# Repacked column units of the input projection weight, with the rope-key columns and the gate-value columns projected in one matmul group

A Trainium2 kernel in raw Bass, reviewed for correctness before it was run.

## The reference

~~~python
import jax, jax.numpy as jnp
from jax import lax
import numpy as np
D_MODEL = 1024
BATCH = 1
SEQ = 512
DEPTH = 2
EPS = 1e-6
RWKV_HEADS = 8
RWKV_HEAD_DIM = 64
RWKV_DIM = RWKV_HEADS * RWKV_HEAD_DIM
DECAY_LORA = 64
AAA_LORA = 64
GATE_LORA = 160
RWKV_IN = 3 * RWKV_DIM + DECAY_LORA + AAA_LORA + GATE_LORA
GN_EPS = 64e-5
MLA_HEADS = 4
MLA_NOPE = 64
MLA_ROPE = 32
MLA_QK = MLA_NOPE + MLA_ROPE
MLA_V = 64
MLA_DIM = MLA_HEADS * MLA_V
Q_LORA = 192
KV_LORA = 128
MLA_IN = Q_LORA + KV_LORA + MLA_ROPE
ROPE_THETA = 10000.0
Q_BLOCK = 128
GMLP_GROUPS = 4
GMLP_GROUP_DIM = 64
GMLP_DIM = GMLP_GROUPS * GMLP_GROUP_DIM
CHUNK = 128
GMLP_IN = 2 * GMLP_DIM
N_IN = RWKV_IN + MLA_IN + GMLP_IN
D_MIX = RWKV_DIM + MLA_DIM + GMLP_DIM
MEM_TOKENS = 256
MEM_HEADS = 4
MEM_HEAD_DIM = 64
MEM_DIM = MEM_HEADS * MEM_HEAD_DIM
N_GROUPS = 4
EXPERTS_PER_GROUP = 8
N_EXPERTS = N_GROUPS * EXPERTS_PER_GROUP
TOP_K = 2
D_EXPERT = 512
MOE_BLOCK = 128
kernel_name = 'hybrid_rwkv7_mla_gmlp_memxattn_hmoe'
def rms_norm(x, g, eps=EPS):
    xf = x.astype(jnp.float32)
    y = xf * lax.rsqrt(jnp.mean(xf * xf, axis=-1, keepdims=True) + eps)
    return (y * g.astype(jnp.float32)).astype(x.dtype)
def token_shift(p, mu):
    prev = jnp.concatenate([jnp.zeros_like(p[:, :1]), p[:, :-1]], axis=1)
    return p + (prev - p) * mu
def rope(x, pos):
    half = x.shape[-1] // 2
    inv = ROPE_THETA ** (-jnp.arange(half, dtype=jnp.float32) * 2.0 / x.shape[-1])
    ang = pos.astype(jnp.float32)[..., None] * inv
    cos = jnp.cos(ang)[:, :, None, :]
    sin = jnp.sin(ang)[:, :, None, :]
    xf = x.astype(jnp.float32)
    x1, x2 = xf[..., :half], xf[..., half:]
    return jnp.concatenate([x1 * cos - x2 * sin, x2 * cos + x1 * sin], axis=-1).astype(x.dtype)
def rwkv7_scan(r, w, k, v, a_, b_):
    B, S, H, N = r.shape
    def step(state, inp):
        r_t, w_t, k_t, v_t, a_t, b_t = inp
        sa = jnp.einsum('bhvk,bhk->bhv', state, a_t)
        state = (state * w_t[:, :, None, :] + sa[..., None] * b_t[:, :, None, :]
                 + v_t[..., None] * k_t[:, :, None, :])
        return state, jnp.einsum('bhvk,bhk->bhv', state, r_t)
    init = jnp.zeros((B, H, N, N), jnp.float32)
    xs = tuple(jnp.moveaxis(t, 1, 0) for t in (r, w, k, v, a_, b_))
    _, ys = lax.scan(step, init, xs)
    return jnp.moveaxis(ys, 0, 1)
def rwkv7_mixer(p, w0, w_up, a0, a_up, g_up, k_k, k_a, r_k, ln_g, ln_b):
    B, S, _ = p.shape
    H, N = RWKV_HEADS, RWKV_HEAD_DIM
    r, k, v, wd, ad, gd = jnp.split(p, np.cumsum([RWKV_DIM, RWKV_DIM, RWKV_DIM, DECAY_LORA, AAA_LORA]).tolist(), axis=-1)
    f32 = jnp.float32
    w_pre = (w0 + jnp.tanh(wd) @ w_up).astype(f32)
    w_log = -jax.nn.softplus(-w_pre) - 0.5
    decay = jnp.exp(-jnp.exp(w_log))
    a = jax.nn.sigmoid((a0 + ad @ a_up).astype(f32))
    g = jax.nn.sigmoid(gd) @ g_up
    hs = lambda t: t.astype(f32).reshape(B, S, H, N)
    r, k, v, decay, a = hs(r), hs(k), hs(v), hs(decay), hs(a)
    kk = k * k_k.astype(f32).reshape(H, N)
    kk = kk / jnp.maximum(jnp.sqrt(jnp.sum(kk * kk, axis=-1, keepdims=True)), 1e-12)
    k = k * (1.0 + (a - 1.0) * k_a.astype(f32).reshape(H, N))
    y = rwkv7_scan(r, decay, k, v, -kk, kk * a)
    mean = jnp.mean(y, axis=-1, keepdims=True)
    var = jnp.mean(jnp.square(y - mean), axis=-1, keepdims=True)
    y = (y - mean) * lax.rsqrt(var + GN_EPS) * ln_g.astype(f32).reshape(H, N) + ln_b.astype(f32).reshape(H, N)
    y = y + jnp.sum(r * k * r_k.astype(f32), axis=-1, keepdims=True) * v
    return (y.reshape(B, S, RWKV_DIM) * g.astype(f32)).astype(p.dtype)
def causal_block_attention(q, k, v):
    B, S, H, Dq = q.shape
    Dv = v.shape[-1]
    nb = S // Q_BLOCK
    qb = q.reshape(B, nb, Q_BLOCK, H, Dq).transpose(1, 0, 2, 3, 4)
    k_pos = jnp.arange(S)
    scale = Dq ** -0.5
    def one(args):
        q_blk, i = args
        s = jnp.einsum('bqhd,bkhd->bhqk', q_blk, k).astype(jnp.float32) * scale
        q_pos = i * Q_BLOCK + jnp.arange(Q_BLOCK)
        s = jnp.where(k_pos[None, :] <= q_pos[:, None], s, -jnp.inf)
        pr = jax.nn.softmax(s, axis=-1).astype(v.dtype)
        return jnp.einsum('bhqk,bkhd->bqhd', pr, v)
    out = lax.map(one, (qb, jnp.arange(nb)))
    return out.transpose(1, 0, 2, 3, 4).reshape(B, S, H * Dv)
def mla_mixer(p, positions, q_norm_g, w_uq, kv_norm_g, w_ukv, q_g, k_g):
    B, S, _ = p.shape
    H = MLA_HEADS
    c_q, c_kv, k_r = jnp.split(p, [Q_LORA, Q_LORA + KV_LORA], axis=-1)
    q = (rms_norm(c_q, q_norm_g) @ w_uq).reshape(B, S, H, MLA_QK)
    kv = (rms_norm(c_kv, kv_norm_g) @ w_ukv).reshape(B, S, H, MLA_NOPE + MLA_V)
    k_nope, v = kv[..., :MLA_NOPE], kv[..., MLA_NOPE:]
    q = jnp.concatenate([q[..., :MLA_NOPE], rope(q[..., MLA_NOPE:], positions)], axis=-1)
    k_rope = jnp.broadcast_to(rope(k_r[:, :, None, :], positions), (B, S, H, MLA_ROPE))
    k = jnp.concatenate([k_nope, k_rope], axis=-1)
    q = rms_norm(q, q_g)
    k = rms_norm(k, k_g)
    return causal_block_attention(q, k, v)
def gmlp_mixer(p, v_norm_g, ws, b):
    B, S, _ = p.shape
    G, Dg = GMLP_GROUPS, GMLP_GROUP_DIM
    z = jax.nn.gelu(p)
    u, v = z[..., :GMLP_DIM], z[..., GMLP_DIM:]
    v = rms_norm(v.reshape(B, S, G, Dg), v_norm_g.reshape(G, Dg))
    v = v.reshape(B, S // CHUNK, CHUNK, G, Dg)
    ws_c = ws * jnp.tril(jnp.ones((CHUNK, CHUNK), ws.dtype))
    sv = jnp.einsum('gts,bcsgd->bctgd', ws_c, v) + b.T[None, None, :, :, None]
    return u * sv.reshape(B, S, GMLP_DIM)
def memory_cross_attention(h, mem_k, mem_v, w_q, q_g, w_o):
    B, S, _ = h.shape
    q = rms_norm((h @ w_q).reshape(B, S, MEM_HEADS, MEM_HEAD_DIM), q_g)
    s = jnp.einsum('bqhd,bkhd->bhqk', q, mem_k).astype(jnp.float32) * (MEM_HEAD_DIM ** -0.5)
    pr = jax.nn.softmax(s, axis=-1).astype(mem_v.dtype)
    o = jnp.einsum('bhqk,bkhd->bqhd', pr, mem_v).reshape(B, S, MEM_DIM)
    return o @ w_o
def grouped_expert_ffn(t, eid, gate, w1, w3, w2):
    N, D = t.shape
    M = eid.shape[0]
    E, BLK = N_EXPERTS, MOE_BLOCK
    tok = jnp.repeat(jnp.arange(N, dtype=jnp.int32), TOP_K)
    order = jnp.argsort(eid)
    s_eid, s_tok, s_gate = eid[order], tok[order], gate[order]
    counts = jnp.bincount(eid, length=E)
    offsets = jnp.cumsum(counts) - counts
    padded = ((counts + BLK - 1) // BLK) * BLK
    p_end = jnp.cumsum(padded)
    p_off = p_end - padded
    dest = p_off[s_eid] + (jnp.arange(M) - offsets[s_eid])
    n_blocks = (M + E * (BLK - 1) + BLK - 1) // BLK
    P = n_blocks * BLK
    row_tok = jnp.full((P,), N, jnp.int32).at[dest].set(s_tok)
    row_gate = jnp.zeros((P,), gate.dtype).at[dest].set(s_gate)
    blk_e = jnp.minimum(jnp.searchsorted(p_end, jnp.arange(n_blocks) * BLK, side='right'), E - 1)
    t_pad = jnp.concatenate([t, jnp.zeros((1, D), t.dtype)], axis=0)
    def one(args):
        rows, e = args
        xb = t_pad[rows]
        hb = jax.nn.silu(xb @ w1[e]) * (xb @ w3[e])
        return hb @ w2[e]
    yb = lax.map(one, (row_tok.reshape(n_blocks, BLK), blk_e)).reshape(P, D)
    yb = yb * row_gate[:, None]
    return jax.ops.segment_sum(yb, row_tok, num_segments=N + 1)[:N]
def hierarchical_moe(h, w_group, b_group, w_expert, b_expert, w1, w3, w2):
    B, S, D = h.shape
    N = B * S
    t = h.reshape(N, D)
    g_prob = jax.nn.softmax((t @ w_group).astype(jnp.float32) + b_group.astype(jnp.float32), axis=-1)
    g_idx = jnp.argmax(g_prob, axis=-1)
    g_w = jnp.take_along_axis(g_prob, g_idx[:, None], axis=-1)[:, 0]
    e_logits = ((t @ w_expert).astype(jnp.float32) + b_expert.astype(jnp.float32)).reshape(N, N_GROUPS, EXPERTS_PER_GROUP)
    e_logits = jnp.take_along_axis(e_logits, g_idx[:, None, None], axis=1)[:, 0]
    e_prob = jax.nn.softmax(e_logits, axis=-1)
    top_p, top_i = lax.top_k(e_prob, TOP_K)
    gate = g_w[:, None] * top_p / jnp.sum(top_p, axis=-1, keepdims=True)
    eid = (g_idx[:, None] * EXPERTS_PER_GROUP + top_i).astype(jnp.int32)
    y = grouped_expert_ffn(t, eid.reshape(-1), gate.reshape(-1), w1, w3, w2)
    return y.reshape(B, S, D).astype(h.dtype)
def setup_inputs(seed: int = 0) -> dict:
    key = jax.random.key(seed)
    ks = jax.random.split(key, 41)
    nrm = lambda k, shape, s: jax.random.normal(k, shape, jnp.float32) * s
    gain = lambda k, shape: 1.0 + 0.05 * jax.random.normal(k, shape, jnp.float32)
    L = DEPTH
    positions = (jax.random.randint(ks[2], (BATCH, 1), 0, 4096)
                 + jnp.arange(SEQ, dtype=jnp.int32)[None, :]).astype(jnp.int32)
    return {
        'x': nrm(ks[0], (BATCH, SEQ, D_MODEL), 1.0),
        'mem': nrm(ks[1], (BATCH, MEM_TOKENS, D_MODEL), 1.0),
        'positions': positions,
        'norm_mix_g': gain(ks[3], (L, D_MODEL)),
        'w_in': nrm(ks[4], (L, D_MODEL, N_IN), D_MODEL ** -0.5),
        'shift_mu': jax.random.uniform(ks[5], (L, RWKV_IN), jnp.float32),
        'rwkv_w0': -0.5 + nrm(ks[6], (L, RWKV_DIM), 0.5),
        'rwkv_w_up': nrm(ks[7], (L, DECAY_LORA, RWKV_DIM), 0.5 * DECAY_LORA ** -0.5),
        'rwkv_a0': nrm(ks[8], (L, RWKV_DIM), 0.1),
        'rwkv_a_up': nrm(ks[9], (L, AAA_LORA, RWKV_DIM), 0.5 * AAA_LORA ** -0.5),
        'rwkv_g_up': nrm(ks[10], (L, GATE_LORA, RWKV_DIM), GATE_LORA ** -0.5),
        'rwkv_k_k': 0.85 + nrm(ks[11], (L, RWKV_DIM), 0.05),
        'rwkv_k_a': gain(ks[12], (L, RWKV_DIM)),
        'rwkv_r_k': nrm(ks[13], (L, RWKV_HEADS, RWKV_HEAD_DIM), 0.1),
        'rwkv_ln_g': gain(ks[14], (L, RWKV_DIM)),
        'rwkv_ln_b': nrm(ks[15], (L, RWKV_DIM), 0.02),
        'mla_q_norm_g': gain(ks[16], (L, Q_LORA)),
        'mla_w_uq': nrm(ks[17], (L, Q_LORA, MLA_HEADS * MLA_QK), Q_LORA ** -0.5),
        'mla_kv_norm_g': gain(ks[18], (L, KV_LORA)),
        'mla_w_ukv': nrm(ks[19], (L, KV_LORA, MLA_HEADS * (MLA_NOPE + MLA_V)), KV_LORA ** -0.5),
        'mla_q_g': gain(ks[20], (L, MLA_QK)),
        'mla_k_g': gain(ks[21], (L, MLA_QK)),
        'gmlp_v_norm_g': gain(ks[22], (L, GMLP_DIM)),
        'gmlp_ws': nrm(ks[23], (L, GMLP_GROUPS, CHUNK, CHUNK), CHUNK ** -0.5),
        'gmlp_b': gain(ks[24], (L, GMLP_GROUPS, CHUNK)),
        'w_out': nrm(ks[25], (L, D_MIX, D_MODEL), D_MIX ** -0.5),
        'mem_norm_g': gain(ks[26], (D_MODEL,)),
        'mem_w_kv': nrm(ks[27], (D_MODEL, 2 * MEM_DIM), D_MODEL ** -0.5),
        'mem_k_g': gain(ks[28], (MEM_HEAD_DIM,)),
        'norm_mem_g': gain(ks[29], (L, D_MODEL)),
        'mem_w_q': nrm(ks[30], (L, D_MODEL, MEM_DIM), D_MODEL ** -0.5),
        'mem_q_g': gain(ks[31], (L, MEM_HEAD_DIM)),
        'mem_w_o': nrm(ks[32], (L, MEM_DIM, D_MODEL), MEM_DIM ** -0.5),
        'norm_ffn_g': gain(ks[33], (L, D_MODEL)),
        'moe_w_group': nrm(ks[34], (L, D_MODEL, N_GROUPS), D_MODEL ** -0.5),
        'moe_b_group': nrm(ks[35], (L, N_GROUPS), 0.01),
        'moe_w_expert': nrm(ks[36], (L, D_MODEL, N_EXPERTS), D_MODEL ** -0.5),
        'moe_b_expert': nrm(ks[37], (L, N_EXPERTS), 0.01),
        'moe_w1': nrm(ks[38], (L, N_EXPERTS, D_MODEL, D_EXPERT), D_MODEL ** -0.5),
        'moe_w3': nrm(ks[39], (L, N_EXPERTS, D_MODEL, D_EXPERT), D_MODEL ** -0.5),
        'moe_w2': nrm(ks[40], (L, N_EXPERTS, D_EXPERT, D_MODEL), D_EXPERT ** -0.5),
    }
def reference(x, mem, positions, norm_mix_g, w_in, shift_mu, rwkv_w0, rwkv_w_up, rwkv_a0, rwkv_a_up,
              rwkv_g_up, rwkv_k_k, rwkv_k_a, rwkv_r_k, rwkv_ln_g, rwkv_ln_b, mla_q_norm_g, mla_w_uq,
              mla_kv_norm_g, mla_w_ukv, mla_q_g, mla_k_g, gmlp_v_norm_g, gmlp_ws, gmlp_b, w_out,
              mem_norm_g, mem_w_kv, mem_k_g, norm_mem_g, mem_w_q, mem_q_g, mem_w_o, norm_ffn_g,
              moe_w_group, moe_b_group, moe_w_expert, moe_b_expert, moe_w1, moe_w3, moe_w2):
    B, S, _ = x.shape
    M = mem.shape[1]
    mkv = (rms_norm(mem, mem_norm_g) @ mem_w_kv).reshape(B, M, 2, MEM_HEADS, MEM_HEAD_DIM)
    mem_k = rms_norm(mkv[:, :, 0], mem_k_g)
    mem_v = mkv[:, :, 1]
    for l in range(DEPTH):
        h = rms_norm(x, norm_mix_g[l])
        proj = h @ w_in[l]
        p_r, p_m, p_g = jnp.split(proj, [RWKV_IN, RWKV_IN + MLA_IN], axis=-1)
        o_r = rwkv7_mixer(token_shift(p_r, shift_mu[l]), rwkv_w0[l], rwkv_w_up[l], rwkv_a0[l], rwkv_a_up[l],
                          rwkv_g_up[l], rwkv_k_k[l], rwkv_k_a[l], rwkv_r_k[l], rwkv_ln_g[l], rwkv_ln_b[l])
        o_m = mla_mixer(p_m, positions, mla_q_norm_g[l], mla_w_uq[l], mla_kv_norm_g[l], mla_w_ukv[l],
                        mla_q_g[l], mla_k_g[l])
        o_g = gmlp_mixer(p_g, gmlp_v_norm_g[l], gmlp_ws[l], gmlp_b[l])
        x = x + jnp.concatenate([o_r, o_m, o_g], axis=-1) @ w_out[l]
        h = rms_norm(x, norm_mem_g[l])
        x = x + memory_cross_attention(h, mem_k, mem_v, mem_w_q[l], mem_q_g[l], mem_w_o[l])
        h = rms_norm(x, norm_ffn_g[l])
        x = x + hierarchical_moe(h, moe_w_group[l], moe_b_group[l], moe_w_expert[l], moe_b_expert[l],
                                 moe_w1[l], moe_w3[l], moe_w2[l])
    return x
_drawn_inputs = setup_inputs
def setup_inputs(seed=0):
    import zlib
    import numpy as np
    out = dict(_drawn_inputs(seed))
    spreads = {}
    factors = {'rwkv_k_k': 3.087,
     'mla_q_norm_g': 3.313,
     'mla_q_g': 2.731,
     'norm_mem_g': 3.492,
     'mem_q_g': 3.064,
     'moe_b_group': 6.072}
    for name, (base, spread) in spreads.items():
        noise = np.random.default_rng([zlib.crc32(name.encode()), seed]).standard_normal(out[name].shape)
        drawn = base * np.exp(spread * noise) if base else spread * noise
        out[name] = __import__('jax').numpy.asarray(drawn.astype(out[name].dtype))
    for name, factor in factors.items():
        out[name] = (out[name] * factor).astype(out[name].dtype)
    return out
~~~

## The kernel before

This version passed the check below.

Parts that the change does not touch are left out, as marked.

~~~python
import numpy as np
import concourse.bass as bass
from concourse import mybir
from contextlib import ExitStack
F32 = mybir.dt.float32
I32 = mybir.dt.int32
ALU = mybir.AluOpType
ACT = mybir.ActivationFunctionType
AX = mybir.AxisListType.X
P = 128
DEPTH, SEQ, D = 2, 512, 1024
NT = SEQ // P
KD = D // P
MEM = 256
RC = 4
RH, RN = 8, 64
HEADS = 4
QK, NOPE, HALF = 96, 64, 16
NG, NE, EPG = 4, 32, 8
DE = 512
HM = DE // P
CAP = 64
EPS, GN_EPS = 1e-6, 64e-5
HALF_DECAY = 0.5 * float(np.exp(-0.5))
BIG = 1e30
PI = float(np.pi)
UNIT_COLS = [(0, 512), (512, 512), (1024, 512), (1536, 480), (2016, 416), (2432, 256)]
TILE = [(P * j, P, j // 4, True) for j in range(15)] + [(1920, 96, 3, False), (2016, P, 4, False),
                                                        (2176, P, 4, False), (2304, P, 4, False)]
TILE_ORDER = [12, 13, 14, 15, 4, 5, 6, 7, 0, 1, 2, 3, 8, 9, 10, 11, 16, 17, 18]
KR_COL, GV_COL = 2144, 2432
COLS = {}
_at = 0
for _name, _n in [("g_mix", 8), ("g_mem", 8), ("g_ffn", 8), ("mu", 15), ("w0", 4), ("a0", 4), ("k_k", 4),
                  ("k_a", 4), ("r_k", 4), ("ln_g", 4), ("ln_b", 4), ("cq_g", 2), ("ckv_g", 1), ("q_g", 1),
                  ("k_g", 1), ("gv_g", 2), ("xq_g", 1)]:
    COLS[_name] = _at
    _at += _n
NCOL = _at
class Chain:
    def __init__(self, sem):
        self.sem, self.n = sem, 0
    def on(self, eng):
        def step(ins):
            self.n += 1
            ins.then_inc(self.sem, 1)
            eng.wait_ge(self.sem, self.n)
        return step
def build(nc, xT_d, memT_d, pos_d, inv_d, colp_d, memcol_d, w_in_d, lora_d, gup_d, gup2_d, wuq_d, wukv_d, wsT_d,
          gb_d, w_out_d, wkv_d, wm_d, wr_d, br_d, we_d, out_d):
    ctx = ExitStack()
    with ctx:
        ys_d = nc.dram_tensor("expert_rows", (NE * CAP, D), F32, kind="Internal").ap()
        def sb(name, shape, dt=F32):
            return ctx.enter_context(nc.sbuf_tensor(name, shape, dt))
        stage = []
        held = [ExitStack()]
        def sem(name):
            stage.append(held[0].enter_context(nc.semaphore(name)))
            return stage[-1]
        def clear(some):
            nums = sorted(x.num for x in some)
            first = nums[0]
            for a, b in zip(nums, nums[1:] + [None]):
                if b != a + 1:
                    nc.sync.sem_clear(range(first, a + 1))
                    first = b
        def end_stage():
            clear(stage)
            nc.all_engine_barrier()
            held[0].close()
            stage.clear()
            held[0] = ExitStack()
        s_ygs = [ctx.enter_context(nc.semaphore(f"rows_gathered{i}")) for i in range(NT)]
        layer_sems = []
        def layer_sem(name):
            layer_sems.append(ctx.enter_context(nc.semaphore(name)))
            return layer_sems[-1]
        B = [ctx.enter_context(nc.psum_tensor(f"bank{i}", [P, 512], F32)) for i in range(8)]
        xT = sb("xT", [P, KD, SEQ])
        hT = sb("hT", [P, KD, SEQ])
        ring = sb("ring", [P, 6, 4096])
        arena = sb("arena", [P, 10880])
        ident = sb("ident", [P, P])
# ... lines 85 to 111 left out
        ST = sb("ST", [P, RC, RN])
# ... lines 113 to 124 left out
        kr = arena[:, 10752:10880].rearrange("p (i n) -> p i n", i=NT)
        def ring_view(unit, first, n):
            return ring[:, unit, first:first + n]
        def fours(ap):
            return ap.rearrange("p (c t) -> p c t", c=RC)
# ... lines 130 to 144 left out
        vch, ach, gch = Chain(s_vc), Chain(s_ac), Chain(s_gp)
        memx = ring[:, 1, 0:2048].rearrange("p (k t) -> p k t", k=KD)
        memh = ring[:, 1, 2048:4096].rearrange("p (k t) -> p k t", k=KD)
        wkv = ring[:, 2, :].rearrange("p (k n) -> p k n", k=KD)
        memcol = small[:, 600:609]
        with nc.Block() as block:
# ... lines 151 to 301 left out
        with nc.Fori(0, DEPTH) as layer:
# ... lines 303 to 307 left out
                        eng.wait_ge(s_or, grown + k + 1)
                    if n0 or k >= 2:
                        eng.wait_ge(s_sqd, n0 * KD + k - 1)
                    eng.activation(sqb[:, k % 2, :], xT[:, k, :], ACT.Square).then_inc(s_sq, 1)
                eng.activation(small[:, 628:629], epsc[:, 0:1], ACT.Sqrt)
            def norm_add(eng, n0, k, sqb, acc):
                eng.wait_ge(s_sq, n0 * KD + k + 1)
                if k:
                    eng.wait_ge(s_sqd, n0 * KD + k)
                    eng.tensor_tensor(acc, acc, sqb[:, k % 2, :], ALU.add).then_inc(s_sqd, 1)
                else:
                    eng.tensor_copy(acc, sqb[:, 0, :]).then_inc(s_sqd, 1)
            def norm_mean(eng, n0, acc):
                eng.wait_ge(s_sqd, (n0 + 1) * KD)
                for i in range(NT):
                    last = nc.tensor.matmul(B[7][:, i:i + 1], acc[:, i * P:(i + 1) * P], ones_mean[:, 0:1],
                                            start=True, stop=True)
                last.then_inc(s_nm, 1)
            def norm_root(eng, n0):
                eng.wait_ge(s_nm, n0 + 1)
                eng.activation(rs4, B[7][:, 0:NT], ACT.Sqrt, bias=epsc[:, 0:1]).then_inc(s_rt, 1)
            def norm_spread(eng, n0):
                eng.wait_ge(s_rr, n0 + 1)
                for i in range(NT):
                    last = nc.tensor.transpose(B[4][:, i * P:(i + 1) * P],
                                               rs4[:, i:i + 1].to_broadcast([P, P]), ident[:, :])
                last.then_inc(s_rb, 1)
            def norm_scale(eng, n0, gain):
                eng.wait_ge(s_rt, n0 + 1)
                eng.reciprocal(rs4, rs4).then_inc(s_rr, 1)
                eng.wait_ge(s_rb, n0 + 1)
                for k in range(KD):
                    eng.scalar_tensor_tensor(out=hT[:, k, :], in0=xT[:, k, :], scalar=col(gain, k), in1=B[4][:, :],
                                             op0=ALU.mult, op1=ALU.mult).then_inc(s_h, 1)
            def head_sums(bank, j, src, weight):
                return nc.tensor.matmul(bank[:, 2 * j:2 * j + 2], src, weight.rearrange("p (e n) -> p e n", e=2)
                                        [:, :, 0], start=True, stop=True)
            def head_spread(out, src):
                for e in range(2):
                    last = nc.tensor.matmul(out[RN * e:RN * (e + 1), :], src[:, e:e + 1].to_broadcast([P, RN]),
                                            ident[:, :], start=True, stop=True)
                return last
            s_win = [sem(f"w_in_loaded{c}") for c in range(6)]
            s_col = sem("columns_loaded")
            s_pj, s_pad, s_sh = sem("proj_done"), sem("proj_copied"), sem("proj_shifted")
            nrm_sq = arena[:, 8704:9728].rearrange("p (a t) -> p a t", a=2)
            nrm_acc = arena[:, 9728:10240]
            shd = nrm_acc
            ins_units = [ring[:, c, 0:KD * w].rearrange("p (k n) -> p k n", k=KD) for c, (_, w) in
                         enumerate(UNIT_COLS)]
            dest = {12: lora, 13: gd, 14: t14, 15: cq2, 16: ckv, 17: uT[:, 0, :], 18: uT[:, 1, :]}
            for c in range(RC):
                dest[c], dest[4 + c], dest[8 + c] = rT[:, c, :], kT[:, c, :], vT[:, c, :]
            NPAR = 7
            with nc.Block() as block:
                @block.sync
                def _(eng):
                    eng.dma_start(colp[:, :], colp_d[lay].rearrange("a p n -> p (a n)")).then_inc(s_col, 16)
                    for c in (3, 1, 0, 2, 4, 5):
                        c0, w = UNIT_COLS[c]
                        eng.dma_start(ring[:, c, 0:KD * w], w_in_d[lay, :, KD * c0:KD * (c0 + w)].rearrange("a p n -> p (a n)")
                                      ).then_inc(s_win[c], 16)
                    eng.dma_start(lora_w[:, :], lora_d[lay].rearrange("a p n -> p (a n)")).then_inc(s_par, 16)
                    eng.dma_start(gup_w[:, :], gup_d[lay].rearrange("a p n -> p (a n)")).then_inc(s_par, 16)
                    eng.dma_start(gup2_w[:, :], gup2_d[lay].rearrange("a p n -> p (a n)")).then_inc(s_par, 16)
                    eng.dma_start(wuq[:, :, :], wuq_d[lay].rearrange("a p k n -> p (a k) n")).then_inc(s_par, 16)
                    eng.dma_start(wukv[:, :], wukv_d[lay].rearrange("a p n -> p (a n)")).then_inc(s_par, 16)
                    eng.dma_start(wr[:, :, :], wr_d[lay].rearrange("a p k n -> p (a k) n")).then_inc(s_par, 16)
                    eng.dma_start(brb[:, :], br_d[lay].broadcast_to([P, NG + NE])).then_inc(s_par, 16)
                    eng.wait_ge(s_par, 16 * NPAR)
                @block.gpsimd
                def _(eng):
                    eng.memset(shp[:, :, 0:1], 0.0).then_inc(s_gp, 1)
                    gch.n += 1
                @block.scalar
                def _(eng):
                    norm_squares(eng, 0, nrm_sq)
                    norm_root(eng, 0)
                    for n, j in enumerate(TILE_ORDER):
                        c0, w, unit, shifted = TILE[j]
                        eng.wait_ge(s_pj, n + 1)
                        if shifted:
                            m = sum(TILE[x][3] for x in TILE_ORDER[:n])
                            if m >= 2:
                                eng.wait_ge(s_sh, m - 1)
                            eng.activation(shp[:, m % 2, 1:SEQ + 1], B[n % 4][:, :], ACT.Copy).then_inc(s_pad, 1)
                        else:
                            eng.activation(dest[j][0:w, :], B[n % 4][0:w, :], ACT.Copy).then_inc(s_pad, 1)
                    n0 = len(TILE_ORDER)
                    eng.wait_ge(s_sh, 15)
                    for i in range(NT):
                        eng.wait_ge(s_pj, n0 + i + 1)
                        eng.activation(gv[:, i, :], B[(n0 + i) % 4][:, 0:256], ACT.Copy)
                        eng.activation(kr[:, i, :], B[(n0 + i) % 4][:, 256:288], ACT.Copy).then_inc(s_pad, 1)
                @block.vector
                def _(eng):
                    v = vch.on(eng)
                    eng.wait_ge(s_col, 16)
                    for k in range(KD):
                        norm_add(eng, 0, k, nrm_sq, nrm_acc)
                    norm_scale(eng, 0, "g_mix")
                    eng.wait_ge(s_gp, 1)
                    m = 0
                    for n, j in enumerate(TILE_ORDER):
                        if not TILE[j][3]:
                            continue
                        eng.wait_ge(s_pad, n + 1)
                        v(eng.tensor_tensor(shd[:, :], shp[:, m % 2, 0:SEQ], shp[:, m % 2, 1:SEQ + 1],
                                            ALU.subtract))
                        eng.scalar_tensor_tensor(out=dest[j], in0=shd[:, :], scalar=col("mu", j),
                                                 in1=shp[:, m % 2, 1:SEQ + 1], op0=ALU.mult,
                                                 op1=ALU.add).then_inc(s_sh, 1)
                        m += 1
                        eng.wait_ge(s_sh, m)
                @block.tensor
                def _(eng):
                    norm_mean(eng, 0, nrm_acc)
                    norm_spread(eng, 0)
                    for n, j in enumerate(TILE_ORDER):
                        c0, w, unit, _s = TILE[j]
                        u0 = c0 - UNIT_COLS[unit][0]
                        eng.wait_ge(s_win[unit], 16)
                        if n >= 4:
                            eng.wait_ge(s_pad, n - 3)
                        for k in range(KD):
                            if n == 0:
                                eng.wait_ge(s_h, k + 1)
                            last = nc.tensor.matmul(B[n % 4][0:w, :], ins_units[unit][:, k, u0:u0 + w], hT[:, k, :],
                                                    start=k == 0, stop=k == KD - 1)
                        last.then_inc(s_pj, 1)
                    n0 = len(TILE_ORDER)
                    eng.wait_ge(s_win[5], 16)
                    for i in range(NT):
                        n = n0 + i
                        eng.wait_ge(s_pad, n - 3)
                        for o, w, unit, u0 in ((256, 32, 4, KR_COL - UNIT_COLS[4][0]), (0, 256, 5, 0)):
                            for k in range(KD):
                                last = nc.tensor.matmul(B[n % 4][:, o:o + w], hT[:, k, i * P:(i + 1) * P],
                                                        ins_units[unit][:, k, u0:u0 + w], start=k == 0,
                                                        stop=k == KD - 1)
                        last.then_inc(s_pj, 1)
            X1, X2, X3, X4, X5, X6 = [fours(ring_view(i // 2, 2048 * (i % 2), 2048)) for i in range(6)]
            AT = fours(hT[:, 4:8, :].rearrange("p c t -> p (c t)"))
            BT = fours(ring_view(5, 0, 2048))
            bonus = fours(hT[:, 0:4, :].rearrange("p c t -> p (c t)"))
            mid = small[:, 0:16].rearrange("p (c n) -> p c n", c=RC)
            lastr = small[:, 16:32].rearrange("p (c n) -> p c n", c=RC)
            fexp = small[:, 32:44].rearrange("p (c n) -> p c n", c=RC)
            sg2 = small[0:32, 64:576]
            s_b1, s_b2, s_b3 = sem("kk_squared"), sem("kk_summed"), sem("kk_floored")
            s_b4, s_b5 = sem("kk_root"), sem("lora_tanh")
            s_b6, s_b7, s_b8 = sem("kk_factors"), sem("kk_factors_spread"), sem("gate_tanh")
            hf = small[:, 576:608]
            s_wp, s_ap, s_th, s_ta = sem("decay_lora"), sem("a_lora"), sem("decay_tanh"), sem("a_tanh")
            s_cr, s_ex, s_bp, s_bs, s_el = (sem("cum_ready"), sem("decay_exps"), sem("bonus_product"),
                                            sem("bonus_summed"), sem("elementwise_done"))
            def flat(ap):
                return ap.rearrange("p c t -> p (c t)")
            def chunks(ap):
                return ap.rearrange("p c (n t) -> p (c n) t", t=P)
            with nc.Block() as block:
                @block.scalar
                def _(eng):
                    a = ach.on(eng)
                    eng.activation(half0[:, 0:8], colp[:, COLS["w0"]:COLS["w0"] + 8], ACT.Copy, scale=0.5)
                    a(eng.activation(lora[0:64, :], lora[0:64, :], ACT.Tanh))
                    eng.sem_inc(s_b5, 1)
                    for c in range(RC):
                        eng.wait_ge(s_ap, c + 1)
                        eng.activation(X4[:, c, :], B[c][:, :], ACT.Tanh, scale=0.5,
                                       bias=half0[:, 4 + c:5 + c]).then_inc(s_ta, 1)
                    for c in range(RC):
                        eng.wait_ge(s_wp, c + 1)
                        eng.activation(X3[:, c, :], B[4 + c][:, :], ACT.Tanh, scale=0.5,
                                       bias=half0[:, c:c + 1]).then_inc(s_th, 1)
                    eng.wait_ge(s_b1, 4)
                    a(eng.activation(flat(X2), flat(X1), ACT.Square))
                    eng.sem_inc(s_b2, 1)
                    eng.activation(gd, gd, ACT.Tanh, scale=0.5)
                    a(eng.activation(sg2, t14[0:32, :], ACT.Tanh, scale=0.5))
                    eng.sem_inc(s_b8, 1)
                    eng.wait_ge(s_b3, 1)
                    eng.activation(hf, hf, ACT.Sqrt).then_inc(s_b4, 1)
                    eng.wait_ge(s_cr, 1)
                    eng.activation(flat(X6), flat(X6), ACT.Exp).then_inc(s_ex, 1)
                    eng.activation(flat(X3), flat(X5), ACT.Exp).then_inc(s_ex, 1)
                    eng.activation(fexp, fexp, ACT.Exp).then_inc(s_ex, 1)
                    eng.wait_ge(s_cr, 2)
# ... lines 496 to 551 left out
                def _(eng):
# ... lines 553 to 571 left out
                    for c in range(RC):
                        eng.wait_ge(s_bp, c + 1)
                        nc.tensor.matmul(B[4 + c][:, :], head_sum[:, :], X4[:, c, :], start=True,
                                         stop=True).then_inc(s_bs, 1)
            big = [ring[:, n, :].rearrange("p (h m t) -> p h m t", h=RH, m=4) for n in range(2)]
            XL = [ring_view(2, 1024 * n, 1024).rearrange("p (h t) -> p h t", h=RH) for n in range(2)]
            XU = [ring_view(2, 2048 + 1024 * n, 1024).rearrange("p (h t) -> p h t", h=RH) for n in range(2)]
# ... lines 579 to 600 left out
            with nc.Block() as block:
                @block.tensor
                def _(eng):
                    def outputs(n):
                        s, tok = n % 2, slice(n * P, (n + 1) * P)
                        for c in range(RC):
                            o = slice(c * P, (c + 1) * P)
                            if n:
                                nc.tensor.matmul(B[6 + s][:, o], STb[s][:, c, :], rT[:, c, tok], start=True,
                                                 stop=False)
                            for m, Z in ((3, fours(Vt[s])), (2, fours(flat(Um)))):
                                for e in range(2):
# ... lines 613 to 617 left out
                    for n0 in (0, 2):
                        flips, levels = 24 * (n0 // 2), 24 * (n0 // 2)
                        for s in range(2):
                            n = n0 + s
                            tok = slice(n * P, (n + 1) * P)
                            for q, src in enumerate((vT, BT, kT)):
                                i = 3 * n + q
                                if i >= 2:
# ... lines 626 to 633 left out
                            for h in range(RH):
# ... lines 635 to 640 left out
                                k_, r_ = kT[rows, h // 2, tok], rT[rows, h // 2, tok]
                                for m, (lt, rt) in enumerate(((a_, b_), (k_, a_), (b_, r_), (k_, r_))):
                                    last = nc.tensor.matmul(bank[:, m * P:(m + 1) * P], lt, rt, start=True, stop=True)
                                last.then_inc(s_g4, 1)
# ... lines 645 to 814 left out
            with nc.Block() as block:
                @block.tensor
                def _(eng):
# ... lines 818 to 826 left out
                    for c in range(RC):
# ... lines 828 to 830 left out
                        last.then_inc(s_gn7, 1)
                        nc.tensor.matmul(B[c][:, :], gup_w[:, c * P:(c + 1) * P], gd, start=True, stop=False)
                        nc.tensor.matmul(B[c][:, :], gup2_w[:, c * P:(c + 1) * P], sg2, start=False,
                                         stop=True).then_inc(s_gg, 1)
                @block.scalar
# ... lines 836 to 843 left out
                def _(eng):
# ... lines 845 to 848 left out
                    for c in range(RC):
# ... lines 850 to 857 left out
                        eng.wait_ge(s_gg, c + 1)
                        v(eng.tensor_tensor(hT[:, c, :], X2[:, c, :], B[c][:, :], ALU.mult))
            end_stage()
            q_sb = ring_view(0, 0, 1536).rearrange("p (i h n) -> p i h n", i=NT, h=HEADS)
# ... lines 862 to 865 left out
            PT = [ring_view(2, 2048 * z, 2048).rearrange("p (j q) -> p j q", j=NT) for z in range(2)]
# ... lines 867 to 890 left out
            s_gw, s_gb = sem("gmlp_w_loaded"), sem("gmlp_b_loaded")
            w_out = ring[:, 3:5, :].rearrange("p u (k n) -> p (u k) n", k=4)
            wmq = ring_view(5, 0, 2048).rearrange("p (k n) -> p k n", k=KD)
            wmo = ring_view(5, 2048, 2048).rearrange("p (k n) -> p k n", k=2)
            SC = float(QK) ** -0.5
# ... lines 896 to 903 left out
            def mla_out(eng, h):
                rows = slice(64 * (h % 2), 64 * (h % 2) + 64)
                eng.wait_ge(s_pv, h + 1)
                eng.activation(hT[rows, 4 + h // 2, :], B[4 + h % 2][rows, :], ACT.Copy).then_inc(s_oc, 1)
            def norm_probs(eng, v, n):
                w = (n % NT + 1) * P
# ... lines 910 to 930 left out
            with nc.Block() as block:
                @block.sync
                def _(eng):
# ... lines 934 to 938 left out
                    for z in range(2):
                        eng.dma_start(ring[:, 3 + z, :], w_out_d[lay, :, 4096 * z:4096 * z + 4096].rearrange("a p n -> p (a n)")
                                      ).then_inc(s_wo[z], 16)
                    eng.dma_start(ring[:, 5, :], wm_d[lay].rearrange("a p n -> p (a n)")).then_inc(s_wm, 16)
                @block.gpsimd
                def _(eng):
# ... lines 945 to 954 left out
                def _(eng):
# ... lines 956 to 976 left out
                    eng.activation(gsq, gv.rearrange("p i (g n) -> p (i g) n", n=RN), ACT.Square).then_inc(s_gq, 1)
                    for z, src in enumerate((q_sb, k_sb)):
                        eng.wait_ge(s_r0, z + 1)
                        if z:
# ... lines 981 to 1009 left out
                def _(eng):
                    v = vch.on(eng)
                    for z, (t, c) in enumerate(((t14, 0), (cq2, 1))):
                        n = P if z == 0 else 96
                        eng.wait_ge(s_l1, z + 1)
# ... lines 1015 to 1049 left out
                    v(eng.reciprocal(g_rs, g_rs))
                    for z, t in enumerate((q_sb, k_sb)):
                        f = t.rearrange("p i h n -> p (i h) n")
                        eng.tensor_tensor(f, f, qk_rs[:, 16 * z:16 * z + 16].unsqueeze(2).to_broadcast(
# ... lines 1054 to 1068 left out
                    for c in range(2):
                        eng.wait_ge(s_sp, c + 1)
                        v(eng.scalar_tensor_tensor(out=gtmp.rearrange("p (n t) -> p n t", t=P),
# ... lines 1072 to 1074 left out
                                                   op0=ALU.mult, op1=ALU.add))
                        v(eng.tensor_tensor(hT[:, 6 + c, :], gtmp, uT[:, c, :], ALU.mult))
                @block.tensor
                def _(eng):
                    eng.wait_ge(s_lw, 1)
                    eng.wait_ge(s_l1, 3)
                    for i in range(NT):
                        t = slice(i * P, (i + 1) * P)
                        nc.tensor.matmul(B[0][:, 2 * i:2 * i + 1], sq14[:, t], lat_w[:, 0:1], start=True, stop=False)
                        nc.tensor.matmul(B[0][:, 2 * i:2 * i + 1], sq15[0:96, t], lat_w[0:96, 1:2], start=False,
                                         stop=True)
                        last = nc.tensor.matmul(B[0][:, 2 * i + 1:2 * i + 2], sqkv[:, t], lat_w[:, 2:3], start=True,
# ... lines 1087 to 1089 left out
                    for i in range(NT):
                        t = slice(i * P, (i + 1) * P)
                        nc.tensor.matmul(B[1 + i][:, 0:384], t14[:, t], wuq[:, 0, :], start=True, stop=False)
                        nc.tensor.matmul(B[1 + i][:, 0:384], cq2[0:96, t], wuq[0:96, 1, :], start=False,
                                         stop=True).then_inc(s_up, 1)
                    eng.wait_ge(s_l3, 1)
# ... lines 1096 to 1117 left out
                    for h in range(HEADS):
                        for i in range(NT):
# ... lines 1120 to 1122 left out
                            nc.tensor.matmul(B[n % 2][:, 0:w], qT[0:QK, h, i * P:w], kTm[0:QK, h, 0:w], start=True,
                                             stop=False)
                            nc.tensor.matmul(B[n % 2][:, w - P:w], ident[:, :], causal[:, :], start=False,
                                             stop=True).then_inc(s_sc, 1)
                            if n >= 2:
# ... lines 1128 to 1140 left out
            PXT = [arena[:, 5632 + 1024 * z:6656 + 1024 * z].rearrange("p (m q) -> p m q", m=2) for z in range(2)]
# ... lines 1142 to 1150 left out
            SCX = float(RN) ** -0.5
            def up_w(u, j, k):
                o = 2048 * j + DE * (k % 4)
                return ring[:, 3 * u + k // 4, o:o + DE]
            def down_w(u, m, half):
                o = D * m + 512 * half
                return ring[:, 3 * u + 2, o:o + 512]
            def expert_row(e):
                return bass.ds(layer * NE + e, 1)
            def load_unit(eng, u, j, e, done):
                eng.dma_start(ring[:, 3 * u + j, :],
                              we_d[expert_row(e), :, j, :].rearrange("a p n -> p (a n)")).then_inc(done, 16)
            def flip_x(eng, h):
# ... lines 1164 to 1196 left out
            with nc.Block() as block:
# ... lines 1198 to 1202 left out
                def _(eng):
                    for z in range(2):
                        eng.wait_ge(s_wo[z], 16)
                    for c in range(KD):
                        if c >= 4:
                            eng.wait_ge(s_or, c - 3)
                        for k in range(KD):
                            last = nc.tensor.matmul(B[c % 4][:, :], w_out[:, k, c * P:(c + 1) * P], hT[:, k, :],
                                                    start=k == 0, stop=k == KD - 1)
                        last.then_inc(s_o, 1)
# ... lines 1213 to 1215 left out
                    for c in range(2):
                        for k in range(KD):
                            if c == 0:
                                eng.wait_ge(s_h, KD + k + 1)
                            last = nc.tensor.matmul(B[c][:, :], wmq[:, k, c * P:(c + 1) * P], hT[:, k, :], start=k == 0,
                                                    stop=k == KD - 1)
                        last.then_inc(s_q0, 1)
# ... lines 1223 to 1322 left out
            GE = 4
            GS = GE * CAP
            selg = [arena[:, 4096 + 1024 * z:5120 + 1024 * z].rearrange("p (i s) -> p i s", i=NT) for z in range(2)]
            xgg = [hT[:, 4 * z:4 * z + 4, :].rearrange("p c t -> p (c t)").rearrange("p (k s) -> p k s", k=KD)
                   for z in range(2)]
            hr = [arena[:, 6144 + 512 * u:6656 + 512 * u] for u in range(2)]
# ... lines 1329 to 1332 left out
            xr0 = arena[:, 9216:9728]
            xg0, spread = hT[:, 0, :], hT[:, 1, :]
            lg = arena[:, 9728:9872].rearrange("p (i n) -> p i n", i=NT)
            em, oh1, oh2, M, tmp = [arena[:, 9872 + 128 * z:10000 + 128 * z].rearrange("p (i n) -> p i n", i=NT)
# ... lines 1337 to 1344 left out
            MORE = 2 * SEQ // CAP
# ... lines 1346 to 1361 left out
            with nc.Block() as block:
# ... lines 1363 to 1367 left out
                def _(eng):
                    norm_spread(eng, 2)
                    for i in range(NT):
                        for k in range(KD):
                            if i == 0:
                                eng.wait_ge(s_h, 2 * KD + k + 1)
                            last = nc.tensor.matmul(B[0][:, i * 36:(i + 1) * 36], hT[:, k, i * P:(i + 1) * P],
                                                    wr[:, k, :], start=k == 0, stop=k == KD - 1)
                    last.then_inc(s_lg, 1)
                    for z in range(2 * NT):
                        if z >= 4:
                            eng.wait_ge(s_htc, z - 3)
                        for k in range(4):
                            kk = 4 * (z % 2) + k
                            last = nc.tensor.transpose(B[3 + z % 4][:, k * P:(k + 1) * P],
                                                       hT[:, kk, (z // 2) * P:(z // 2 + 1) * P], ident[:, :])
                        last.then_inc(s_ht, 1)
                    eng.wait_ge(s_rt2, 1)
                    for i in range(NT):
                        for j in range(i):
                            nc.tensor.matmul(B[1][:, i * NE:(i + 1) * NE], ones[:, :], M[:, j, :], start=j == 0,
                                             stop=False)
                        nc.tensor.matmul(B[1][:, i * NE:(i + 1) * NE], before[:, :], M[:, i, :], start=i == 0,
                                         stop=True)
# ... lines 1392 to 1407 left out
                def _(eng):
# ... lines 1409 to 1447 left out
                    v(eng.tensor_tensor(gates, gates, tmp, ALU.add))
                    for k, (oh, gate) in enumerate(((oh1, gate1), (oh2, gate2))):
                        v(eng.tensor_tensor(tmp, rank, oh, ALU.mult))
                        v(eng.tensor_reduce(slot, tmp, AX, ALU.add))
# ... lines 1452 to 1520 left out
            GROUPS = NE // GE
# ... lines 1522 to 1726 left out
                    for i in range(NT):
                        eng.wait_ge(s_cb, i + 1)
                        for half in range(2):
                            for k in range(4):
                                kk = 4 * half + k
                                last = nc.tensor.transpose(B[2 * i + half][:, k * P:(k + 1) * P],
                                                           yg[0][i][:, kk * P:(kk + 1) * P], ident[:, :])
                        last.then_inc(s_cf, 1)
            clear(layer_sems)
            end_stage()
        s_out = ctx.enter_context(nc.semaphore("out_written"))
        with nc.Block() as block:
            @block.sync
            def _(eng):
                eng.dma_start(out_d, xT[:, :, :]).then_inc(s_out, 16)
                eng.wait_ge(s_out, 16)
_F = np.float32
def pack(inputs):
    c = np.ascontiguousarray
    L = DEPTH
    def cols(a, n):
        return a.reshape(L, n, P).transpose(0, 2, 1)
    def zeros(*s):
        return np.zeros(s, _F)
    i = {k: np.asarray(v) for k, v in inputs.items()}
    mu = np.concatenate([i["shift_mu"], zeros(L, 15 * P - i["shift_mu"].shape[1])], 1)
    qn = i["mla_q_norm_g"]
    cq = np.stack([np.concatenate([zeros(L, 32), qn[:, :96]], 1), np.concatenate([qn[:, 96:], zeros(L, 32)], 1)], 2)
    pad32 = zeros(L, 32)
    colp = np.concatenate([
        cols(i["norm_mix_g"], 8), cols(i["norm_mem_g"], 8), cols(i["norm_ffn_g"], 8), cols(mu, 15),
        cols(i["rwkv_w0"], 4), cols(i["rwkv_a0"], 4), cols(i["rwkv_k_k"], 4), cols(i["rwkv_k_a"], 4),
        cols(i["rwkv_r_k"].reshape(L, 512), 4), cols(i["rwkv_ln_g"], 4), cols(i["rwkv_ln_b"], 4), cq,
        i["mla_kv_norm_g"][:, :, None], np.concatenate([i["mla_q_g"], pad32], 1)[:, :, None],
        np.concatenate([i["mla_k_g"], pad32], 1)[:, :, None], cols(i["gmlp_v_norm_g"], 2),
        np.concatenate([i["mem_q_g"], i["mem_q_g"]], 1)[:, :, None]], 2)
    memcol = np.concatenate([i["mem_norm_g"].reshape(8, P).T,
                             np.concatenate([i["mem_k_g"], i["mem_k_g"]])[:, None]], 1)
    wuq = i["mla_w_uq"]
    wuq = np.stack([np.concatenate([zeros(L, 32, 384), wuq[:, :96]], 1),
                    np.concatenate([wuq[:, 96:], zeros(L, 32, 384)], 1)], 2)
    wr = np.concatenate([i["moe_w_group"], i["moe_w_expert"]], 2).reshape(L, 8, P, NG + NE).transpose(0, 2, 1, 3)
    inv = np.power(_F(10000.0), -np.arange(HALF, dtype=_F) * _F(2.0) / _F(32)).astype(_F)
    gup = i["rwkv_g_up"]
    def rows(a):
        k = a.shape[-2] // P
        a = a.reshape(a.shape[:-2] + (k, P, a.shape[-1]))
        return np.moveaxis(a, -2, -3).reshape(a.shape[:-3] + (P, -1))
    w_in = np.concatenate([rows(i["w_in"][:, :, c0:c0 + w]) for c0, w in UNIT_COLS], 2)
    up = np.stack([rows(i[f"moe_w{j}"].reshape(L * NE, D, DE)).reshape(L * NE, P, 2, 2048) for j in (1, 3)], 3)
    down = rows(i["moe_w2"].reshape(L * NE, DE, D))
    we = np.concatenate([up.reshape(L * NE, P, 2, 4096), down[:, :, None]], 2)
    out = {
        "xT": i["x"][0].T.reshape(KD, P, SEQ).transpose(1, 0, 2),
        "memT": i["mem"][0].T.reshape(KD, P, MEM).transpose(1, 0, 2),
        "pos": i["positions"][0].reshape(NT, P).T,
        "inv": np.repeat(inv[None], P, 0),
        "colp": colp, "memcol": memcol, "w_in": w_in,
        "lora": np.concatenate([i["rwkv_w_up"], i["rwkv_a_up"]], 1),
        "gup": gup[:, :P], "gup2": gup[:, P:], "wuq": wuq, "wukv": i["mla_w_ukv"],
        "wsT": i["gmlp_ws"].transpose(0, 3, 1, 2), "gb": i["gmlp_b"], "w_out": rows(i["w_out"]),
        "wkv": rows(i["mem_w_kv"]).reshape(P, KD, -1), "wm": np.concatenate([rows(i["mem_w_q"]), rows(i["mem_w_o"])], 2),
        "wr": wr,
        "br": np.concatenate([i["moe_b_group"], i["moe_b_expert"]], 1),
        "we": we,
    }
    return {k: c(a) for k, a in out.items()}
def kernel(**inputs):
    import concourse.bacc as _bacc
    from concourse.bass_utils import run_bass_kernel_spmd as _run
    nc = _bacc.Bacc("TRN2", target_bir_lowering=False, num_devices=1)
    arrays, args = {}, []
    for name, a in pack(inputs).items():
        arrays[f"in_{name}"] = a
        args.append(nc.dram_tensor(f"in_{name}", a.shape, mybir.dt.from_np(a.dtype), kind="ExternalInput").ap())
    out = nc.dram_tensor("out_xT", (P, KD, SEQ), F32, kind="ExternalOutput").ap()
    build(nc, *args, out)
    r = _run(nc, [arrays], core_ids=[0])
    got = r.results[0]["out_xT"]
    return np.ascontiguousarray(got.transpose(1, 0, 2).reshape(D, SEQ).T)[None]
~~~

## The change

Each ring unit now holds a list of column ranges of `w_in`, joined on the host, so a unit may hold columns that are not adjacent in the source. The 32 rope-key columns are copied behind the 256 gate-value columns in unit 5. The token-major part of the projection then takes one 288-column accumulation group per token tile instead of a 32-column group and a 256-column group, which saves 32 matmuls per layer. `TILE` now gives offsets inside a unit instead of absolute columns.

~~~diff
--- before.py
+++ after.py
@@ -23,13 +23,15 @@
 EPS, GN_EPS = 1e-6, 64e-5
 HALF_DECAY = 0.5 * float(np.exp(-0.5))
 BIG = 1e30
 PI = float(np.pi)
-UNIT_COLS = [(0, 512), (512, 512), (1024, 512), (1536, 480), (2016, 416), (2432, 256)]
-TILE = [(P * j, P, j // 4, True) for j in range(15)] + [(1920, 96, 3, False), (2016, P, 4, False),
-                                                        (2176, P, 4, False), (2304, P, 4, False)]
+UNIT_COLS = [[(0, 512)], [(512, 512)], [(1024, 512)], [(1536, 480)], [(2016, 128), (2176, 256), (2144, 32)],
+             [(2432, 256), (2144, 32)]]
+UNIT_W = [sum(w for _, w in unit) for unit in UNIT_COLS]
+UNIT_AT = [sum(UNIT_W[:c]) for c in range(6)]
+TILE = [(P * (j % 4), P, j // 4, True) for j in range(15)] + [(384, 96, 3, False), (0, P, 4, False),
+                                                              (P, P, 4, False), (2 * P, P, 4, False)]
 TILE_ORDER = [12, 13, 14, 15, 4, 5, 6, 7, 0, 1, 2, 3, 8, 9, 10, 11, 16, 17, 18]
-KR_COL, GV_COL = 2144, 2432
 COLS = {}
 _at = 0
 for _name, _n in [("g_mix", 8), ("g_mem", 8), ("g_ffn", 8), ("mu", 15), ("w0", 4), ("a0", 4), ("k_k", 4),
                   ("k_a", 4), ("r_k", 4), ("ln_g", 4), ("ln_b", 4), ("cq_g", 2), ("ckv_g", 1), ("q_g", 1),
@@ -352,10 +354,10 @@
             s_pj, s_pad, s_sh = sem("proj_done"), sem("proj_copied"), sem("proj_shifted")
             nrm_sq = arena[:, 8704:9728].rearrange("p (a t) -> p a t", a=2)
             nrm_acc = arena[:, 9728:10240]
             shd = nrm_acc
-            ins_units = [ring[:, c, 0:KD * w].rearrange("p (k n) -> p k n", k=KD) for c, (_, w) in
-                         enumerate(UNIT_COLS)]
+            ins_units = [ring[:, c, 0:KD * w].rearrange("p (k n) -> p k n", k=KD) for c, w in
+                         enumerate(UNIT_W)]
             dest = {12: lora, 13: gd, 14: t14, 15: cq2, 16: ckv, 17: uT[:, 0, :], 18: uT[:, 1, :]}
             for c in range(RC):
                 dest[c], dest[4 + c], dest[8 + c] = rT[:, c, :], kT[:, c, :], vT[:, c, :]
             NPAR = 7
@@ -363,9 +365,9 @@
                 @block.sync
                 def _(eng):
                     eng.dma_start(colp[:, :], colp_d[lay].rearrange("a p n -> p (a n)")).then_inc(s_col, 16)
                     for c in (3, 1, 0, 2, 4, 5):
-                        c0, w = UNIT_COLS[c]
+                        c0, w = UNIT_AT[c], UNIT_W[c]
                         eng.dma_start(ring[:, c, 0:KD * w], w_in_d[lay, :, KD * c0:KD * (c0 + w)].rearrange("a p n -> p (a n)")
                                       ).then_inc(s_win[c], 16)
                     eng.dma_start(lora_w[:, :], lora_d[lay].rearrange("a p n -> p (a n)")).then_inc(s_par, 16)
                     eng.dma_start(gup_w[:, :], gup_d[lay].rearrange("a p n -> p (a n)")).then_inc(s_par, 16)
@@ -423,10 +425,9 @@
                 def _(eng):
                     norm_mean(eng, 0, nrm_acc)
                     norm_spread(eng, 0)
                     for n, j in enumerate(TILE_ORDER):
-                        c0, w, unit, _s = TILE[j]
-                        u0 = c0 - UNIT_COLS[unit][0]
+                        u0, w, unit, _s = TILE[j]
                         eng.wait_ge(s_win[unit], 16)
                         if n >= 4:
                             eng.wait_ge(s_pad, n - 3)
                         for k in range(KD):
@@ -439,13 +440,11 @@
                     eng.wait_ge(s_win[5], 16)
                     for i in range(NT):
                         n = n0 + i
                         eng.wait_ge(s_pad, n - 3)
-                        for o, w, unit, u0 in ((256, 32, 4, KR_COL - UNIT_COLS[4][0]), (0, 256, 5, 0)):
-                            for k in range(KD):
-                                last = nc.tensor.matmul(B[n % 4][:, o:o + w], hT[:, k, i * P:(i + 1) * P],
-                                                        ins_units[unit][:, k, u0:u0 + w], start=k == 0,
-                                                        stop=k == KD - 1)
+                        for k in range(KD):
+                            last = nc.tensor.matmul(B[n % 4][:, 0:288], hT[:, k, i * P:(i + 1) * P],
+                                                    ins_units[5][:, k, :], start=k == 0, stop=k == KD - 1)
                         last.then_inc(s_pj, 1)
             X1, X2, X3, X4, X5, X6 = [fours(ring_view(i // 2, 2048 * (i % 2), 2048)) for i in range(6)]
             AT = fours(hT[:, 4:8, :].rearrange("p c t -> p (c t)"))
             BT = fours(ring_view(5, 0, 2048))
@@ -1771,9 +1770,10 @@
     def rows(a):
         k = a.shape[-2] // P
         a = a.reshape(a.shape[:-2] + (k, P, a.shape[-1]))
         return np.moveaxis(a, -2, -3).reshape(a.shape[:-3] + (P, -1))
-    w_in = np.concatenate([rows(i["w_in"][:, :, c0:c0 + w]) for c0, w in UNIT_COLS], 2)
+    w_in = np.concatenate([rows(np.concatenate([i["w_in"][:, :, c0:c0 + w] for c0, w in unit], 2))
+                           for unit in UNIT_COLS], 2)
     up = np.stack([rows(i[f"moe_w{j}"].reshape(L * NE, D, DE)).reshape(L * NE, P, 2, 2048) for j in (1, 3)], 3)
     down = rows(i["moe_w2"].reshape(L * NE, DE, D))
     we = np.concatenate([up.reshape(L * NE, P, 2, 4096), down[:, :, None]], 2)
     out = {
~~~

## The check

The check is the build for the chip, then a run in the instruction-level simulator with its race detector on. The run must end, and the outputs must be finite and agree with the reference within bounds. The ways it can end:

A. it passes
B. a data race: two accesses to the same memory (SBUF, PSUM or DRAM) that nothing orders, a PSUM bank conflict among them
C. a semaphore race: a wait that different increments can meet, or an increment or clear that is not ordered with a wait and can change what the wait sees
D. deadlock or hang: instructions wait on each other for ever, whether the build finds the cycle, the simulator stops, or the run times out
E. NaN or inf turns up in an output or on the way
F. wrong values: finite, but they differ from the reference by more than the check allows
G. a read of memory that was never written or still holds another tile's data, or an access out of bounds
H. the build refuses the kernel: no space, an operand or instruction that the hardware rules do not allow, or a check of the builder such as low-precision accumulation
I. the chip stops the program with an error

## The review, before the run

**Column layout.** This is the riskiest part, because a slip would give finite but wrong numbers. The source columns are: RWKV 0–1823, c_q 1824–2015, c_kv 2016–2143, k_r 2144–2175, gMLP u 2176–2431, gMLP v 2432–2687.
- Units 0–2 are unchanged. Tile j sits at `P * (j % 4)` of unit `j // 4`, which is column 128j as before.
- Unit 3 starts at 1536. Tiles 12, 13 and 14 are at 0, 128 and 256. Tile 15 is at 384, so column 1920, width 96, ending exactly at 480.
- Unit 4 is `[(2016, 128), (2176, 256), (2144, 32)]`. Offset 0 is c_kv, and 128 and 256 are the two halves of u. These match `dest[16]`, `dest[17]` and `dest[18]`. Its last 32 columns are loaded and no longer read, which is harmless.
- Unit 5 is `[(2432, 256), (2144, 32)]`: gate values at 0:256, rope keys at 256:288. ScalarE copies `[:, 0:256]` into `gv` and `[:, 256:288]` into `kr`, the same order.

**Host packing against the DMA.** `UNIT_W` is 512, 512, 512, 480, 416, 288. `UNIT_AT` is 0, 512, 1024, 1536, 2016, 2432, and the total is 2720. `pack` joins the ranges on axis 2, and `rows` turns (L, 1024, w) into (L, P, 8·w). Unit c therefore begins at 8·`UNIT_AT[c]`, as the DMA slice assumes. The last slice ends at 8·2720 = 21760, the array's width, and `kernel` takes the DRAM shape from the packed array.

**SBUF.** Unit 5 now fills `ring[:, 5, 0:2304]` instead of 0:2048, inside the 4096 of the unit. `ins_units[5]` is [P, 8, 288] over the same bytes, all written by the DMA. The 256 new columns deserve the least trust, since some definitions are elided.
- No visible first-stage buffer lies there: `nrm_sq`, `nrm_acc` and `kr` are in `arena`, `X1`–`X6` are in units 0–2, and `BT` is unit 5 0:2048 in a later block.
- `wmo` at 2048:4096 is loaded after `end_stage()`.
- The expert weights of the previous layer fill all of unit 5, so nothing persistent can live there, and the layer ends in a barrier.
- The definition of `shp` is not shown. The projection outputs appear to fill `arena`, so its own tensor is the likely home. A place that reaches into columns 2048:2304 of ring unit 5 would collide with the wider load.

**PSUM.** Output `B[n % 4][:, 0:288]` is 1152 bytes per partition, inside one 2 KiB bank. There is now one accumulation group per bank visit, with `start=k == 0` and `stop=k == KD - 1`. All 288 columns read by ScalarE are written. The old version ran two groups one after the other in that bank, so the new form is simpler.

**Semaphores.** `s_pj` still rises once per tile and once per token tile: 19 + 4 = 23 increments. ScalarE waits up to `n0 + i + 1` = 23. `s_pad` also reaches 23. For n = 19 + i the PE waits for n − 3 = 16 + i, which is the copy of visit n − 4, the last user of that bank. `eng.wait_ge(s_win[5], 16)` covers the only weight unit the last loop reads, and `s_win[4]` is still awaited by tiles 16–18. No wait lost its increment.

**Reuse of `gv`.** `shd` is `nrm_acc`, which appears to lie under `gv`. `eng.wait_ge(s_sh, 15)` before the gate-value copies is unchanged.

**Matmul operands.** The stationary operand is [128, 128] from `hT`. The moving operand is [128, 288] fp32, unit step, under the 512-column limit that the Trainium skill's PSUM page gives for one matmul.

**Names.** `KR_COL` and `GV_COL` are gone, and the only visible use was the replaced loop. ScalarE unpacks `c0` from `TILE[j]` but does not use it. VectorE reads only `TILE[j][3]`.

**Numerics.** Each output column sums the same eight products in the same order as before, so the result does not move.

Chances: A 0.92, B 0.03, C 0.005, D 0.01, E 0.005, F 0.015, G 0.005, H 0.01, I 0.0.

Forecast: A

## The result

The version passed the check. It also gave the right result on a Trainium2 chip.

## An earlier try

An earlier version of this change read memory that it had not written, or went out of bounds:

~~~text
RuntimeError: Attempt to read data for sbuf tensor ring (id: 8) accessed memory that's partially uninitialized
~~~

From that version to this one:

~~~diff
--- before.py
+++ after.py
@@ -18,19 +18,19 @@
 QK, NOPE, HALF = 96, 64, 16
 NG, NE, EPG = 4, 32, 8
 DE = 512
 HM = DE // P
 CAP = 64
 EPS, GN_EPS = 1e-6, 64e-5
 HALF_DECAY = 0.5 * float(np.exp(-0.5))
 BIG = 1e30
 PI = float(np.pi)
-UNIT_COLS = [[(0, 512)], [(512, 512)], [(1024, 512)], [(1536, 480)], [(2016, 128), (2176, 256)],
+UNIT_COLS = [[(0, 512)], [(512, 512)], [(1024, 512)], [(1536, 480)], [(2016, 128), (2176, 256), (2144, 32)],
              [(2432, 256), (2144, 32)]]
 UNIT_W = [sum(w for _, w in unit) for unit in UNIT_COLS]
 UNIT_AT = [sum(UNIT_W[:c]) for c in range(6)]
 TILE = [(P * (j % 4), P, j // 4, True) for j in range(15)] + [(384, 96, 3, False), (0, P, 4, False),
                                                               (P, P, 4, False), (2 * P, P, 4, False)]
 TILE_ORDER = [12, 13, 14, 15, 4, 5, 6, 7, 0, 1, 2, 3, 8, 9, 10, 11, 16, 17, 18]
 COLS = {}
 _at = 0
 for _name, _n in [("g_mix", 8), ("g_mem", 8), ("g_ffn", 8), ("mu", 15), ("w0", 4), ("a0", 4), ("k_k", 4),
~~~

## Which parts matter

Each of these was run through the same check:

- the change without its part at lines 356 to 357 (from `ins_units = [ring[:, c, 0:KD * w].rearrange("p (k n) -> p k n", k=KD) `) of the kernel before: was refused by the build ("ValueError: not enough values to unpack (expected 2, got 1) /   line 1803, in kernel: build(nc, *args, out) /   line 358, in build: ins_units = [ring[:, c, 0:KD * w].rearrange("p (k n) -> p k n", k=KD) for c, (_, w) in")

## Why

**Unit 4's extent, decided by the earlier try.** The earlier version differs from this one only in unit 4 of `UNIT_COLS`, which lacked `(2144, 32)`. `UNIT_W[4]` was then 384 and the load `ring[:, c, 0:KD * w]` wrote columns 0:3072 of the unit. With the extra range the width is 416, as before the change, and the load writes 0:3328.

Host packing, DMA offsets and views all follow `UNIT_COLS`, directly or through `UNIT_W` and `UNIT_AT`, so both versions are consistent in themselves. The one difference in which columns of `ring` these loads write is `ring[:, 4, 3072:3328]`. The run stopped with "accessed memory that's partially uninitialized" on `ring`, so something reads at least some of those bytes.

It is not the projection: tiles 16 to 18 read offsets 0, 128 and 256 with width 128, which ends at 384. The other uses of unit 4 that are printed are loads or follow a load, so the reader sits in lines left out above. The 32 unused columns therefore keep the unit's written extent what it was.

The old layout put other values in those bytes, since the rope-key columns stood at 128 instead of 384. Both versions pass, which suggests that the values do not matter to the result. It does not prove it.

**All users of the table.** `UNIT_COLS` now holds lists of ranges. With the old `ins_units` comprehension left in, the build refused: "ValueError: not enough values to unpack (expected 2, got 1)". The pattern `(_, w)` met a unit holding a single range. The DMA and `pack` were also moved to the new form; versions without those parts were not run.

**Column order.** Unit 5 is `[(2432, 256), (2144, 32)]`, so the output of `ins_units[5][:, k, :]` has gate values in 0:256 and rope keys in 256:288. ScalarE copies `[:, 0:256]` to `gv` and `[:, 256:288]` to `kr`. Swapping the two ranges would give finite wrong values (not run). In unit 4, offset 128 must be the first half of u; leaving the rope keys between the two ranges would shift tiles 17 and 18 by 32 columns (not run).

**Source offsets.** The DMA takes `KD * c0` with `c0` from `UNIT_AT`: 0, 512, 1024, 1536, 2016, 2432. `pack` joins the units in the same order with the same widths, and the last slice ends at 8·2720 = 21760, the packed width.

**PSUM.** One group writes 288 fp32 columns, 1152 bytes, inside one bank. Each bank visit has one `start=k == 0` and one `stop`. All the columns ScalarE reads are written. `eng.wait_ge(s_pad, n - 3)` still waits for the copy of the visit that last used the bank.

**Counts.** `s_pj` and `s_pad` each reach 19 + 4 = 23 per layer, as before, because the removed inner loop carried no increment of its own. `s_win[5]` covers the only unit the last loop now reads, and the wait stands before that loop.

**Not settled.** No run names the reader of the tail of unit 4, nor what it does with the bytes.

## On a chip

The result states that this version also gave the right result on a Trainium2 chip, so its values are confirmed there, though nothing shown says over how many runs or inputs. The earlier try was not shown on a chip, and nothing shown says what the unwritten tail of unit 4 would have held or done there.

## The review in hindsight

The forecast was right. The deciding step was working out the offsets of every unit and tile, and matching `UNIT_AT` and `UNIT_W` in the DMA against the order in which `pack` joins the ranges. The semaphore count of 23 and the single 288-column group covered the synchronisation and the PSUM use of the new loop.

One step was weaker than it looked: "Its last 32 columns are loaded and no longer read, which is harmless." It is true that no projection matmul reads them. The earlier try shows that without them this version fails, because the width that they add to each of the eight rows keeps columns 3072:3328 of unit 4 written.

The printed code gave a reason to ask: the author's list loads 32 columns twice, and `UNIT_W[4]` stays at 416, exactly the old width. The reader itself is in lines left out above, so it could not have been named. The review placed its least trust in the widening of unit 5, while the fault that really occurred on the way was in the extent of unit 4. Its 0.005 for G was borne out for this version, which keeps the old extent of unit 4, but the review does not show that this extent was checked.

## What to carry to other kernels

When a load into a shared buffer is made narrower, the bytes it no longer writes matter as much as the ones it does: look for any reader of that buffer that counts on the old extent, because the load may have been the only thing that initialised them. A load that looks redundant can be what keeps a range written, so find out why it is there before removing it. When a table changes its shape, find every line that unpacks it; here one line left in the old form was refused by the build.
